# A change to a kernel

A Trainium2 kernel in Tile. Each change is traced through the code before it is run; then its result is given, and at the end why.

## The inputs

From the reference program:

~~~python
D_MODEL = 2048
BATCH = 1
SEQ = 256
DEPTH = 1
MEM_LEN = 256
RMS_EPS = 1e-6
MLSTM_HEADS = 4
MLSTM_WIDTH = D_MODEL // 2
MLSTM_V_DIM = MLSTM_WIDTH // MLSTM_HEADS
MLSTM_QK_DIM = MLSTM_V_DIM // 2
MLSTM_QK_WIDTH = MLSTM_HEADS * MLSTM_QK_DIM
MLSTM_CHUNK = 64
GATE_SOFTCAP = 15.0
RWKV_WIDTH = D_MODEL // 2
RWKV_HEAD = 64
RWKV_HEADS = RWKV_WIDTH // RWKV_HEAD
RWKV_DECAY_RANK = 64
RWKV_A_RANK = 64
RWKV_GATE_RANK = 160
RWKV_GN_EPS = 64e-5
MLSTM_COLS = (MLSTM_QK_WIDTH, MLSTM_QK_WIDTH, MLSTM_WIDTH, MLSTM_WIDTH, MLSTM_HEADS, MLSTM_HEADS)
RWKV_COLS = (RWKV_WIDTH, RWKV_WIDTH, RWKV_WIDTH, RWKV_DECAY_RANK, RWKV_A_RANK, RWKV_GATE_RANK)
MLSTM_TOTAL = sum(MLSTM_COLS)
RWKV_TOTAL = sum(RWKV_COLS)
GATE_TOTAL = 2 * D_MODEL
IN_COLS = MLSTM_TOTAL + RWKV_TOTAL + GATE_TOTAL
XATTN_HEADS = 4
XATTN_HEAD_DIM = 128
XATTN_WIDTH = XATTN_HEADS * XATTN_HEAD_DIM
D_FF = 4 * D_MODEL
CONV_WIDTH = 3
kernel_name = "hybrid_mlstm_rwkv7_gated_xattn_convffn"
~~~

## The kernel

This version passes the check below. Parts that the changes do not touch are left out, as marked.

~~~python
import math
from contextlib import ExitStack
import numpy as np
import concourse.bass as bass
import concourse.tile as tile
from concourse import mybir
F32 = mybir.dt.float32
F32R = mybir.dt.float32r
U8 = mybir.dt.uint8
AF = mybir.ActivationFunctionType
ALU = mybir.AluOpType
AX = mybir.AxisListType
P = 128
D = 2048
S = 256
# ... lines 16 to 18 left out
CAP = 15.0
DECAY = -math.exp(-0.5)
DFF = 8192
# ... lines 22 to 38 left out
NCON = _o
class Meter:
    def __init__(self, eng, fixed, per):
        self.eng, self.fixed, self.per, self.spent = eng, fixed, per, 0.0
    def __getattr__(self, name):
# ... lines 44 to 46 left out
        def call(out, *a, **k):
            n = 1
            for w in out.shape[1:]:
                n *= w
            self.spent += self.fixed + self.per * n
# ... lines 52 to 58 stand in the diff
        self.cd = self.ca = 0.0
        self.tick = 0
    def _piece(self, s):
        d0, a0 = self.dve.spent, self.act.spent
        try:
            next(s["gen"])
        except StopIteration:
            s["done"] = True
        self.cd -= self.dve.spent - d0
        self.ca -= self.act.spent - a0
        if s["done"]:
            for l in (self.bulk, self.back, self.chains):
                if s in l:
                    l.remove(s)
    def add(self, gen, chain=0, phase=0, back=False):
        s = {"gen": gen, "done": False, "gap": chain, "next": self.tick + phase}
        (self.chains if chain else self.back if back else self.bulk).append(s)
        return s
    def half(self):
        self.tick += 1
        self.cd = min(self.cd + self.RATE_D, self.CAP)
        self.ca = min(self.ca + self.RATE_A, self.CAP)
        if (self.bulk or self.back) and self.cd > 0 and self.ca > 0:
            self._piece((self.bulk or self.back)[0])
        for s in list(self.chains):
# ... lines 84 to 89 stand in the diff
                self._piece(self.bulk[0])
            elif s in self.back:
                self._piece(self.back[0])
            else:
                self._piece(s)
# ... lines 95 to 98 left out
def _layer(ctx, tc, nc, d, dbg):
    act, dve = Meter(nc.scalar, 200.0, 0.83), Meter(nc.vector, 70.0, 1.04)
# ... lines 101 to 107 stand in the diff
        return mp.tile(shape or [P, 8, S], dt, tag="U", bufs=7, name=name)
    def T2(name, shape=None, dt=F32):
        return mp.tile(shape or [P, 2, S], dt, tag="T2", bufs=6, name=name)
    def EV(name, shape=None):
        return mp.tile(shape or [P, 2, S], F32, tag="ev", bufs=1, name=name)
    def big(name, shape=None, dt=F32):
        return mp.tile(shape or [P, KD, S], dt, tag="big", bufs=2, name=name)
    def hT(name):
        return mp.tile([P, KD, S], F32R, tag="hT", bufs=2, name=name)
    def C(name, tag, shape=None, dt=F32):
        return mp.tile(shape or [P, S], dt, tag=tag, bufs=1, name=name)
    def small(name, shape, bufs=2):
        return mp.tile(shape, F32, tag="sm_" + name, bufs=bufs, name=name)
    def acc(name, shape=None):
        return pp.tile(shape or [P, 512], F32, tag="acc", bufs=4, name=name)
    def aux(name, shape=None):
        return pp.tile(shape or [P, 512], F32, tag="aux", bufs=4, name=name)
    def mm(out, lhsT, rhs, start=True, stop=True):
        pe.matmul(out, lhsT, rhs, start=start, stop=stop, skip_group_check=True)
    x0 = [U("x0"), U("x1")]
    xq = [x0[c // 4][:, c % 4 * 2:c % 4 * 2 + 2] for c in range(8)]
# ... lines 129 to 141 stand in the diff
    def ccol(n, w, o=0):
        return con[:, CC[n] + o:CC[n] + o + w]
    ident = ccol("id", 128)
# ... lines 145 to 147 left out
    ones = cp.tile([P, 1], F32, name="ones")
# ... lines 149 to 159 left out
        act.activation(hi, src, AF.Identity, scale=g)
        dve.scalar_tensor_tensor(lo, src, g, hi, op0=ALU.mult, op1=ALU.subtract)
    def bc(ap, n):
        return ap.unsqueeze(1).broadcast_to((ap.shape[0], n, ap.shape[1]))
    class Stat:
# ... lines 165 to 172 stand in the diff
            if self.n == 0:
                self.start()
                act.activation(self.acc, src, AF.Square)
            else:
                q = EV("sq")
# ... lines 178 to 200 stand in the diff
            self.src = [s for b in blocks for s in b["srcs"]]
            self.raw, self.st, self.nd, self.ns, self.nl = {}, {}, 0, 0, 0
# ... lines 203 to 209 stand in the diff
        def hi(self, upto):
# ... lines 211 to 217 stand in the diff
        def lo(self, upto):
# ... lines 219 to 225 stand in the diff
    def run():
# ... lines 227 to 233 stand in the diff
            if len(pend) >= 2:
                side.need(pend[-2])
# ... lines 236 to 238 left out
            if b["kind"] == "fm":
                banks = [b["pool"]("fm", [P, 2, S]) for _ in range((nm + 1) // 2)]
            else:
# ... lines 242 to 255 stand in the diff
                            o = banks[m // 2][:, m % 2]
                            a, c = wh[:, kj, m * P:(m + 1) * P], wl[:, kj, m * P:(m + 1) * P]
                            mm(o, a, xh, start=(first and m % 2 == 0), stop=False)
                            mm(o, a, xl, start=False, stop=False)
# ... lines 260 to 267 stand in the diff
                            mm(banks[t], a, wh[:, kj], start=first, stop=False)
# ... lines 269 to 278 stand in the diff
        return [d[name][blk, c] for c in range(d[name].shape[1])]
    hh, hl = hT("hh"), hT("hl")
    xs0 = lambda k: (hh[:, k], hl[:, k])
    st0 = Stat("st0")
    def x_piece(c):
        for j in range(2):
            split_gain(hh[:, c * 2 + j], hl[:, c * 2 + j], xq[c][:, j], pcol("mixg", c * 2 + j))
        if c == 0:
            st0.start()
            pool.tensor_mul(st0.acc, xq[c], xq[c])
        else:
            q = EV("sq")
            pool.tensor_mul(q, xq[c], xq[c])
# ... lines 292 to 301 stand in the diff
                                 op0=ALU.mult, op1=ALU.add)
    M, tasks = {}, {}
    def sm_evac(ps):
# ... lines 305 to 307 left out
        pr = EV("pr")
        dve.tensor_mul(pr, ps[0], bc(st0.rb, 2))
        wa, gl0 = C("wa", "m0"), C("gl0", "mt0")
# ... lines 311 to 313 left out
        pr = EV("pr")
        dve.tensor_mul(pr[:, 0], ps[1][:, 0], st0.rb)
        gl1 = C("gl1", "m1")
# ... lines 317 to 320 left out
        act.copy(R[0][0:4, 0], pr[32:36, 0])
        act.copy(R[0][0:4, 1], pr[64:68, 0])
# ... lines 323 to 329 stand in the diff
            for n in range(2):
                q = aux("zw")
# ... lines 332 to 334 left out
        at = U("at")
        M["at"] = at
        for p2 in range(4):
# ... lines 338 to 341 left out
            for j in range(2):
                p = p2 * 2 + j
                act.activation(at[:, p], q[:, j], AF.Sigmoid, bias=pcol("a0", p))
# ... lines 345 to 361 stand in the diff
        dve.tensor_copy(lm, lmf)
        yield
    cols = cp.tile([P, 8, 4], F32, name="cols")
    enm = cp.tile([P, 2, 4], F32, name="enm")
    CI = {(0, 0): 0, (0, 1): 1, (0, 2): 2, (0, 3): 3, (1, 2): 4, (1, 3): 5}
    def gates():
# ... lines 368 to 384 left out
        src, alt = R4[4], R4[5]
# ... lines 386 to 393 left out
        src, alt = R4[2], R4[3]
# ... lines 395 to 418 left out
        for dq in (1, 2, 3):
            for c in range(4):
                if c < dq:
# ... lines 422 to 427 stand in the diff
        for i, (v, h) in enumerate(((cl4, 0), (csr[1], 0), (csr[2], 0), (csr[3], 0), (csr[2], 1), (csr[3], 1),
# ... lines 429 to 453 left out
    def r_evac(hf):
        def gen(ps):
            if hf == 0:
                M["rr"] = U("rr")
            for g in range(2):
                pr = EV("pr")
                dve.tensor_mul(pr, ps[g], bc(st0.rb, 2))
                for j in range(2):
                    p = hf * 4 + g * 2 + j
                    shiftmix(M["rr"][:, p], pr[:, j], p)
                yield
        return gen
    def k_evac(hf):
        def gen(ps):
# ... lines 468 to 473 stand in the diff
                dve.tensor_mul(pr, ps[g], bc(st0.rb, 2))
                for j in range(2):
                    p = hf * 4 + g * 2 + j
                    shiftmix(kr[:, p, 0:S], pr[:, j], 8 + p)
                yield
# ... lines 479 to 484 stand in the diff
        KR, BK, at, lw, rr = M["KR"], M["BK"], M["at"], M["lw"], M["rr"]
        ss = slice(p0, p0 + 2)
        kt = U("kt", [P, 4, 2, S])
        k2, kk, nr, ep = (kt[:, i] for i in range(4))
        kr = BK.rearrange("p a c s t -> p a (c s t)")[:, ss, 0:S]
        f8 = lambda v: v.rearrange("p a (c t) -> p (a c) t", c=4)
        KR8, BK8 = (v[:, ss].rearrange("p a c s t -> p (a c) s t") for v in (KR, BK))
# ... lines 492 to 497 stand in the diff
            mm(q[:, j], ccol("bones", 128), nr[:, j])
# ... lines 499 to 506 left out
        act.activation(nr, nr, AF.Exp, scale=-0.5)
# ... lines 508 to 518 left out
        act.activation(nr, q, AF.Exp, scale=-1.0)
# ... lines 520 to 529 left out
        KR, BK = M["KR"], M["BK"]
# ... lines 531 to 572 left out
        yield
# ... lines 574 to 580 stand in the diff
                M["vT"] = U("vT")
            for g in range(2):
                p0 = hf * 4 + g * 2
                pr = EV("pr")
# ... lines 585 to 592 left out
    def bonus(hf):
        if hf == 0:
            M["bv"] = U("bv")
        for g in range(2):
            p0 = hf * 4 + g * 2
# ... lines 598 to 600 left out
            dve.tensor_mul(M["bv"][:, p0:p0 + 2], q, M["vT"][:, p0:p0 + 2])
            yield
# ... lines 603 to 609 stand in the diff
        bd = bc(ccol("bd", 64), 4).rearrange("p j (b s) -> p j b s", b=4)
        def lmask(l, k):
            return bc(lm[:, l, k], 4)
        def heads():
            for j in range(4):
                for e in range(2):
                    yield j, e
        ysb = None
        for c in range(4):
# ... lines 619 to 621 left out
            for j in range(4):
                pe.transpose(q[:, j], flat(BK[:, p0 + j, c]), ident)
            bkt = C("bkt", f"bkt{hf}", [P, 4, 128])
# ... lines 625 to 636 stand in the diff
            for o, src in ((m, M["CM"]), (mt, M["CT"])):
                v = src[:, :, u0:u0 + 4].rearrange("p s j -> p j s").unsqueeze(2).broadcast_to((P, 4, 4, 16))
                dve.tensor_mul(o.rearrange("p j (b s) -> p j b s", b=4), v, bd)
            uv = C("uv", f"uv{hf}", [P, 2, 4, 64])
            q = aux("vwin", [P, 4, 64])
            for j, e in heads():
                mm(q[E2[1 - e], j], vT[E2[e], p0 + j, c * 64:(c + 1) * 64], con[E2[e], e * 64:e * 64 + 64])
# ... lines 644 to 679 stand in the diff
            if c < 3:
                q2 = aux("Tn", [P, 4, 64])
# ... lines 682 to 725 left out
            for j in range(4):
                act.activation(z[:, j], q[:, j], AF.Identity, scale=pcol("lng", p0 + j), bias=pcol("lnb", p0 + j))
# ... lines 728 to 734 stand in the diff
            tasks["hb"] = side.add(hb_split(), back=True)
# ... lines 736 to 742 stand in the diff
                o = qk[:, i * 4 + g * 2:i * 4 + g * 2 + 2]
                if i == 0:
                    dve.tensor_mul(o, ps[g], bc(st0.rb, 2))
                else:
# ... lines 747 to 752 stand in the diff
                        mm(q[:, jt * 256:jt * 256 + 256 - jt * 128], qk[:, 4 + h, jt * 128:(jt + 1) * 128],
# ... lines 754 to 756 left out
        return gen
# ... lines 758 to 763 stand in the diff
            yield
        return gen
# ... lines 766 to 771 stand in the diff
            yield
            if n == 1:
                yield from mlstm()
# ... lines 775 to 812 left out
        for k2 in range(4):
# ... lines 814 to 826 left out
        for p2 in range(4):
# ... lines 828 to 831 left out
        def gen(ps):
            sg = [T2("sg") for _ in range(2)]
            M["sg", i, cb] = sg
            for g in range(2):
                dve.tensor_mul(sg[g], ps[g], bc(st0.rb, 2))
                act.activation(sg[g], sg[g], AF.Sigmoid)
                yield
# ... lines 839 to 857 left out
    def y_evac(b, st, key, gname):
        def gen(ps):
# ... lines 860 to 898 stand in the diff
        block("fm", W("w_in", 4 + hf), xs0, v_evac(hf))
    def drain_bulk():
# ... lines 901 to 907 stand in the diff
        o1 = block("tm", W("w_in", 10 + n), xs0, o_evac(n))
    def need_hb():
        for hf in range(2):
            side.need(tasks[hf])
        side.need(tasks["hb"])
    sty = Stat("sty")
    stm = Stat("stm", "ysb0")
    def mem_prep():
        M["mh"], M["ml"] = hT("mh"), hT("ml")
        ts = []
        for c in range(10):
# ... lines 919 to 921 left out
            if c >= 2:
# ... lines 923 to 926 left out
                stm.add(t)
# ... lines 928 to 949 stand in the diff
            sp.dma_start(M["xr"][i], d["x"][:, i * 8:i * 8 + 8])
# ... lines 951 to 954 left out
    for b in range(4):
        block("fm", W("w_mo", b), mo_xs, y_evac(b, sty, "z1", "postg"),
              before=load_x if b == 1 else None)
    stx = Stat("stx")
# ... lines 959 to 1010 stand in the diff
            q = aux("xo", [P, 2, S])
# ... lines 1012 to 1041 stand in the diff
            n = len(M["ac"])
            M["ac"].append(big("ac") if n < 2 else U("ac"))
        return M["ac"][k // 16][:, k % 16] if k < 32 else M["ac"][2 + (k - 32) // 8][:, (k - 32) % 8]
    def fu_evac(b):
        def gen(ps):
            us = [C("us", f"gr{g}", [P, 2, S]) for g in range(2)]
            tt = [[C("tg", f"m{j}") for j in range(2)], [C("tu", f"mt{j}") for j in range(2)]]
# ... lines 1049 to 1053 left out
            def taps(i):
                for j in range(2):
                    f = i * 64 + b * 2 + j
                    o, u = tt[i][j], us[i][:, j]
                    dve.scalar_tensor_tensor(o[:, 1:S], u[:, 0:S - 1], cv[:, 1, f:f + 1], o[:, 1:S],
# ... lines 1059 to 1064 stand in the diff
            dve.tensor_mul(us[1], ps[1], bc(stf.rb, 2))
            yield
# ... lines 1067 to 1072 left out
            yield
            for j in range(2):
# ... lines 1075 to 1083 stand in the diff
    def asplit(k):
        if k not in M["as"]:
            n = k // 2
            a = C("ah", AT[n % 2], [P, 2, S], F32R)
            b_ = C("al", AT[2 + n % 2], [P, 2, S], F32R)
            for j in range(2):
                split(a[:, j], b_[:, j], actile((k + j) % 64))
                M["as"][k + j] = (a[:, j], b_[:, j])
        return M["as"][k]
# ... lines 1093 to 1132 stand in the diff
    k, n = w.shape
# ... lines 1134 to 1137 left out
def constants():
    con = np.zeros((P, NCON), np.float32)
    i = np.arange(P)
    con[:, CC["id"]:CC["id"] + 128] = np.eye(P)
    same = (i[:, None] // 64) == (i[None] // 64)
# ... lines 1143 to 1167 left out
    put("xpostg", _ptile(f["xattn_post_norm"][0]))
    put("fpostg", _ptile(f["ffn_post_norm"][0]))
    put("mixg", _ptile(f["mix_pre_norm"][0]))
    put("xg", _ptile(f["xattn_pre_norm"][0]))
    put("mg", _ptile(f["mem_norm"][0]))
    put("fg", _ptile(f["ffn_pre_norm"][0]))
# ... lines 1174 to 1177 left out
    put("kk", _ptile(f["rwkv_k_k"][0]))
# ... lines 1179 to 1202 left out
    fu = f["ffn_w_up"][0].reshape(D, 2, 32, 256).transpose(0, 2, 1, 3).reshape(D, 2 * DFF)
# ... lines 1204 to 1219 left out
~~~

## The check

Each version is built for the chip and then run in the instruction-level simulator with its race detector on. The run must end, and the outputs must be finite and agree with the reference within bounds. A version can fail by a data race, a semaphore race, a deadlock, NaN or inf, wrong values, a read of memory that it has not written, or a refusal by the build. The simulator fills memory that was never written with NaN and refuses most reads of bytes that still belong to an earlier tile. Tile gives a tile its slot at its first write; tiles of one tag take their slots in the order in which the code first writes them, while other ready work may be reordered; a deadlock over slots is found when the kernel is built.

## Change 1, to the kernel above

~~~diff
--- before.py
+++ after.py
@@ -52,7 +52,7 @@
             return f(out, *a, **k)
         return call
 class Spread:
-    RATE_D, RATE_A, CAP = 720.0, 820.0, 1400.0
+    RATE_D, RATE_A, CAP = 600.0, 820.0, 1200.0
     def __init__(self, act, dve):
         self.act, self.dve = act, dve
         self.bulk, self.back, self.chains = [], [], []
@@ -84,6 +84,9 @@
             if self.tick >= s["next"] and self.cd > -700 and self.ca > -700:
                 self._piece(s)
                 s["next"] = self.tick + s["gap"]
+    def until(self, s, ready):
+        while not ready():
+            self._piece(s)
     def need(self, s):
         while s and not s["done"]:
             if s in self.bulk:
@@ -101,7 +104,7 @@
     pool, pe, sp = nc.gpsimd, nc.tensor, nc.sync
     side = Spread(act, dve)
     cp = ctx.enter_context(tc.tile_pool(name="cp", bufs=1))
-    wp = ctx.enter_context(tc.tile_pool(name="wp", bufs=3))
+    wp = ctx.enter_context(tc.tile_pool(name="wp", bufs=4))
     mp = ctx.enter_context(tc.tile_pool(name="mp", bufs=1))
     pp = ctx.enter_context(tc.tile_pool(name="pp", bufs=4, space=bass.MemoryType.PSUM))
     def U(name, shape=None, dt=F32):
@@ -129,13 +132,7 @@
     par = cp.tile([P, NPAR], F32, name="par")
     act.dma_start(par, d["par"])
     con = cp.tile([P, NCON], F32, name="con")
-    act.dma_start(con, d["con"])
     up = U("up", [P, 2, 1024])
-    gup = U("gup", [P, 2, 1024])
-    act.dma_start(up[0:65, 0], d["w_up"])
-    act.dma_start(up[64:128, 1], d["a_up"])
-    act.dma_start(gup[:, 0], d["g_up"][0:128])
-    act.dma_start(gup[0:32, 1], d["g_up"][128:160])
     lm = cp.tile([P, 2, 2, 64], U8, name="lm")
     def pcol(n, i=0, w=1):
         return par[:, PC[n] + i:PC[n] + i + w]
@@ -165,8 +162,8 @@
         def __init__(self, name, tag=None):
             self.name, self.tag = name, tag or "ysb1"
             self.rc = cp.tile([P, 2], F32, name=name + "_c")
-            self.rb = cp.tile([P, S], F32, tag="strb", bufs=2, name=name + "_b")
             self.n = 0
+            self.done = False
         def start(self):
             self.acc = C(self.name, self.tag, [P, 2, S])
         def add(self, src, eng=None):
@@ -178,23 +175,45 @@
                 act.activation(q, src, AF.Square)
                 (eng or dve).tensor_add(self.acc, self.acc, q)
             self.n += 1
-        def finish(self, ps=None):
-            ps = ps or aux
-            q = ps("st", [P, 2])
-            for t in range(2):
-                for j in range(2):
-                    mm(q[:, t:t + 1], self.acc[:, j, t * P:(t + 1) * P], ones, start=(j == 0), stop=(j == 1))
+        def fold(self):
+            dve.tensor_add(self.acc[:, 0], self.acc[:, 0], self.acc[:, 1])
+            self.parts = [self.acc[:, 0]]
+        def last(self, src, tag):
+            self.fold()
+            q = C("sql", tag, [P, 2, S])
+            act.activation(q, src, AF.Square)
+            self.parts += [q[:, 0], q[:, 1]]
+        def column(self):
+            q = aux("st", [P, 2])
+            for i, v in enumerate(self.parts):
+                for t in range(2):
+                    mm(q[:, t:t + 1], v[:, t * P:(t + 1) * P], ones, start=(i == 0 and t == 0),
+                       stop=(i == len(self.parts) - 1))
             rstd_of(self.rc, q, D)
-            yield
-            q = ps("stb", [P, S])
+            self.done = True
+        def row(self):
+            q = aux("stb", [P, S])
             for t in range(2):
                 mm(q[:, t * P:(t + 1) * P], self.rc[:, t:t + 1].broadcast_to((P, P)), ident)
-            dve.tensor_copy(self.rb, q)
+            return q
+        def column_of_sums(self, n=1):
+            self.fold()
+            for _ in range(n):
+                yield
+            self.column()
+            self.done = False
+            for _ in range(n):
+                yield
+            self.done = True
+        def finish(self, n=2):
+            yield from self.column_of_sums(n)
+            self.rb = cp.tile([P, S], F32, tag="strb", bufs=2, name=self.name + "_b")
+            dve.tensor_copy(self.rb, self.row())
             yield
     blocks = []
-    def block(kind, srcs, xs, evac, before=None, cols=512, pool_=None, pre=None):
+    def block(kind, srcs, xs, evac, before=None, cols=512, pool_=None, pre=None, bankwise=False, tail=0):
         blocks.append(dict(kind=kind, srcs=srcs, xs=xs, evac=evac, before=before, cols=cols,
-                           pool=pool_ or acc, pre=pre, task=None))
+                           pool=pool_ or acc, pre=pre, task=None, bankwise=bankwise, tail=tail))
         return blocks[-1]
     class Feed:
         def __init__(self):
@@ -203,7 +222,7 @@
         def dma(self, upto):
             while self.nd <= min(upto, len(self.src) - 1):
                 s = self.src[self.nd]
-                r = wp.tile(list(s.shape), F32, tag="raw", bufs=3, name="raw")
+                r = wp.tile(list(s.shape), F32, tag="raw", bufs=2, name="raw")
                 sp.dma_start(r, s)
                 self.raw[self.nd] = r
                 self.nd += 1
@@ -211,7 +230,7 @@
             while self.ns <= min(upto, len(self.src) - 1):
                 self.dma(self.ns)
                 r = self.raw[self.ns]
-                wh = wp.tile(list(r.shape), F32R, tag="wh", bufs=3, name="wh")
+                wh = wp.tile(list(r.shape), F32R, tag="wh", bufs=4, name="wh")
                 nc.scalar.copy(wh, r)
                 self.st[self.ns] = [wh, None]
                 self.ns += 1
@@ -219,7 +238,7 @@
             self.hi(upto)
             while self.nl <= min(upto, len(self.src) - 1):
                 r = self.raw.pop(self.nl)
-                wl = wp.tile(list(r.shape), F32R, tag="wl", bufs=3, name="wl")
+                wl = wp.tile(list(r.shape), F32R, tag="wl", bufs=4, name="wl")
                 nc.vector.tensor_sub(wl, r, self.st[self.nl][0])
                 self.st[self.nl][1] = wl
                 self.nl += 1
@@ -227,7 +246,7 @@
         feed = Feed()
         for c in range(8):
             sp.dma_start(xq[c], d["x"][:, c * 2:c * 2 + 2])
-            feed.dma(min(c, 2))
+            feed.dma(min(c, 1))
         i = 0
         pend = []
         for b in blocks:
@@ -242,14 +261,20 @@
                 banks = [b["pool"]("tm") for _ in range(2)]
             nk = sum(s.shape[1] for s in b["srcs"])
             k = 0
+            nt = len(b["srcs"]) if b["bankwise"] else b["tail"]
+            if nt:
+                b["srcs"], tail = b["srcs"][:-nt], b["srcs"][-nt:]
             for ci, s in enumerate(b["srcs"]):
                 if b["pre"]:
                     b["pre"](ci, feed)
                 feed.lo(i + 1)
-                feed.hi(i + 2)
+                side.half()
+                ahead = b["xs"](k)
+                feed.lo(i + 3)
+                feed.dma(i + 5)
                 wh, wl = feed.st.pop(i)
                 for kj in range(s.shape[1]):
-                    xh, xl = b["xs"](k)
+                    xh, xl = b["xs"](k) if kj else ahead
                     first, last = k == 0, k == nk - 1
                     if b["kind"] == "fm":
                         for m in range(nm):
@@ -260,8 +285,6 @@
                             mm(o, c, xh, start=False, stop=last)
                             if nm == 8 and m == 3:
                                 side.half()
-                                feed.lo(i + 2)
-                                feed.dma(i + 5)
                     else:
                         for t in range(2):
                             a, e = xh[:, t * P:(t + 1) * P], xl[:, t * P:(t + 1) * P]
@@ -269,10 +292,30 @@
                             mm(banks[t], e, wh[:, kj], start=False, stop=False)
                             mm(banks[t], a, wl[:, kj], start=False, stop=last)
                     k += 1
-                    side.half()
-                    feed.lo(i + 2)
-                    feed.dma(i + 5)
+                    if kj + 1 < s.shape[1]:
+                        side.half()
                 i += 1
+            if nt:
+                feed.lo(i + nt - 1)
+                steps = []
+                for s in tail:
+                    w = feed.st.pop(i)
+                    for kj in range(s.shape[1]):
+                        steps.append((w[0][:, kj], w[1][:, kj]) + tuple(b["xs"](k)))
+                        k += 1
+                    i += 1
+                for g, o in enumerate(banks):
+                    for si, (wh, wl, xh, xl) in enumerate(steps):
+                        for m in range(2):
+                            c = slice((g * 2 + m) * P, (g * 2 + m + 1) * P)
+                            mm(o[:, m], wh[:, c], xh, start=(b["bankwise"] and si == 0 and m == 0), stop=False)
+                            mm(o[:, m], wh[:, c], xl, start=False, stop=False)
+                            mm(o[:, m], wl[:, c], xh, start=False, stop=si == len(steps) - 1)
+                        if si % 2:
+                            side.half()
+                    if g == 0:
+                        feed.lo(i + 1)
+                feed.dma(i + 3)
             b["task"] = side.add(b["evac"](banks))
             pend.append(b["task"])
     def W(name, blk):
@@ -292,10 +335,18 @@
             pool.tensor_add(st0.acc, st0.acc, q)
     def pre_sm(ci, feed):
         if ci == 0:
-            x_piece(0)
-            feed.lo(0)
-        if ci + 1 < 8:
-            x_piece(ci + 1)
+            for c in range(3):
+                x_piece(c)
+                feed.lo(c)
+        if ci + 3 < 8:
+            x_piece(ci + 3)
+        if ci == 4:
+            sp.dma_start(con, d["con"])
+    def pre_r0(ci, feed):
+        if ci == 0:
+            sp.dma_start(up[0:65, 0], d["w_up"])
+        if ci == 1:
+            sp.dma_start(up[64:128, 1], d["a_up"])
     def shiftmix(out, pr, mi, rows=slice(0, P)):
         dve.tensor_scalar(out[rows], pr[rows], om[rows, mi:mi + 1], None, op0=ALU.mult)
         dve.scalar_tensor_tensor(out[rows, 1:S], pr[rows, 0:S - 1], pcol("mu", mi)[rows], out[rows, 1:S],
@@ -323,7 +374,9 @@
         tw = C("tw", "mt1")
         act.activation(tw[0:64], wa[0:64], AF.Tanh)
         pool.memset(tw[64:65], 1.0)
-        yield
+        side.add(sm_rest(tw, wa, gl0, gl1), back=True)
+        yield
+    def sm_rest(tw, wa, gl0, gl1):
         lw = U("lw", [P, 2, 1024])
         M["lw"] = lw
         for t in range(2):
@@ -345,17 +398,19 @@
             yield
         act.activation(gl0, gl0, AF.Sigmoid)
         act.activation(gl1[0:32], gl1[0:32], AF.Sigmoid)
-        gT = U("gT")
-        M["gT"] = gT
+        M["gl"] = gl0, gl1
+        yield from lmask_load()
+    def gate():
+        gl0, gl1 = M["gl"]
+        gT = M["gT"] = U("gT")
         for p2 in range(4):
+            w = M["gup"][p2]
             q = aux("zg", [P, 2, S])
             for j in range(2):
-                p = p2 * 2 + j
-                mm(q[:, j], gup[:, 0, p * P:(p + 1) * P], gl0, stop=False)
-                mm(q[:, j], gup[0:32, 1, p * P:(p + 1) * P], gl1[0:32], start=False)
+                mm(q[:, j], w[:, 0, j * P:(j + 1) * P], gl0, stop=False)
+                mm(q[:, j], w[0:32, 1, j * P:(j + 1) * P], gl1[0:32], start=False)
             act.copy(gT[:, p2 * 2:p2 * 2 + 2], q)
             yield
-        yield from lmask_load()
     def lmask_load():
         lmf = C("lmf", "bkt0", [P, 2, 2, 64])
         act.dma_start(lmf, d["lm"])
@@ -422,6 +477,8 @@
                     dve.tensor_scalar(csr[dq][:, c], cl4[:, c], wsum[:, c, dq:dq + 1], None, op0=ALU.add)
                 elif c < 2 * (dq // 2) + 2:
                     pool.tensor_copy(csr[dq][:, c], cl4[:, c])
+            yield
+        for _ in range(4):
             yield
         fl = lambda v: v.rearrange("p c t -> p (c t)")
         q8 = aux("gcol", [P, 8, 4])
@@ -468,6 +525,12 @@
             if hf == 0:
                 M["KR"] = big("KR", [P, 8, 4, 2, 64])
                 M["BK"] = big("BK", [P, 8, 4, 2, 64])
+            else:
+                side.need(tasks["gates"])
+                M["gup"] = [T2("gup") for _ in range(4)]
+                for p2, w in enumerate(M["gup"]):
+                    sp.dma_start(w[:, 0], d["g_up"][0:128, p2 * 256:p2 * 256 + 256])
+                    sp.dma_start(w[0:32, 1], d["g_up"][128:160, p2 * 256:p2 * 256 + 256])
             kr = M["BK"].rearrange("p a c s t -> p a (c s t)")
             for g in range(2):
                 pr = EV("pr")
@@ -479,6 +542,7 @@
             for g in range(2):
                 tasks["k"] = side.add(k_group(hf * 4 + g * 2), back=True)
             if hf == 1:
+                side.add(gate(), back=True)
                 side.add(inverses(), back=True)
         return gen
     def k_group(p0):
@@ -492,6 +556,7 @@
         for j in range(2):
             act.activation(kk[:, j], kr[:, j], AF.Identity, scale=pcol("kk", p0 + j))
         act.activation(nr, kk, AF.Square)
+        yield
         yield
         q = aux("ssk", [P, 2, S])
         for j in range(2):
@@ -574,7 +639,7 @@
     def start_rwkv():
         for hf in range(2):
             if M.get("inv") and ("v", hf) in M and hf not in tasks:
-                tasks[hf] = side.add(rwkv(hf), chain=2, phase=hf)
+                tasks[hf] = side.add(rwkv(hf), chain=3, phase=hf)
     def v_evac(hf):
         def gen(ps):
             if hf == 0:
@@ -603,7 +668,7 @@
     E2 = [slice(0, 64), slice(64, 128)]
     T = [cp.tile([P, 4, 64], F32, name=f"T{hf}") for hf in range(2)]
     def rwkv(hf):
-        KR, BK, vT, gT = M["KR"], M["BK"], M["vT"], M["gT"]
+        KR, BK, vT = M["KR"], M["BK"], M["vT"]
         sm, im = ccol("sm", 64), ccol("im", 64)
         p0 = hf * 4
         flat = lambda ap: ap.rearrange("p a t -> p (a t)")
@@ -625,12 +690,12 @@
             act.copy(bkt, q)
             gr = C("gr", f"gr{hf}", [P, 2, 4, 64])
             ab = C("ab", f"ab{hf}", [P, 2, 4, 64])
+            qs = [aux("gram", [P, 4, 128]) for _ in range(2)]
+            for j, e in heads():
+                mm(qs[e][:, j], flat(BK[E2[e], p0 + j, c]), flat(KR[E2[e], p0 + j, c]))
             for e in range(2):
-                q = aux("gram", [P, 4, 128])
-                for j in range(4):
-                    mm(q[:, j], flat(BK[E2[e], p0 + j, c]), flat(KR[E2[e], p0 + j, c]))
-                dve.tensor_mul(ab[:, e], q[:, :, 0:64], bc(sm, 4))
-                dve.tensor_mul(gr[:, e], q[:, :, 64:128], bc(im, 4))
+                dve.tensor_mul(ab[:, e], qs[e][:, :, 0:64], bc(sm, 4))
+                dve.tensor_mul(gr[:, e], qs[e][:, :, 64:128], bc(im, 4))
                 yield
             m, mt = C("m", f"m{hf}", [P, 4, 64]), C("mt", f"mt{hf}", [P, 4, 64])
             u0 = hf * 16 + c * 4
@@ -644,36 +709,41 @@
             for e in range(2):
                 act.copy(uv[E2[1 - e], e], q[E2[1 - e]])
             yield
-            xs_ = C("xs", f"xs{hf}", [P, 4, 64])
             for l in range(2):
                 q = aux("lv1", [P, 4, 64])
                 for j, e in heads():
                     mm(q[E2[e], j], ab[E2[e], e, j], m[E2[e], j])
-                t1 = C("t1", f"t1{hf}", [P, 4, 64])
-                act.copy(t1, q)
                 if l == 0:
+                    t1 = [uv[E2[e], e] for e in range(2)]
+                    act.copy(t1[0], q[E2[0]])
+                    dve.tensor_copy(t1[1], q[E2[1]])
+                else:
+                    act.copy(m, q)
+                    t1 = [m[E2[e]] for e in range(2)]
                     q = aux("X", [P, 4, 64])
                     for j, e in heads():
                         mm(q[E2[e], j], ab[E2[1 - e], e, j], uv[E2[1 - e], e, j])
-                    act.copy(xs_, q)
-                elif c:
-                    q = aux("X0", [P, 4, 64])
-                    for j, e in heads():
-                        mm(q[E2[e], j], KR[E2[e], p0 + j, c, 0], T[hf][E2[e], j])
-                    dve.tensor_add(xs_, xs_, q)
+                    for e in range(2):
+                        act.copy(uv[E2[e], e], q[E2[e]])
+                    if c:
+                        q = aux("X0", [P, 4, 64])
+                        for j, e in heads():
+                            mm(q[E2[e], j], KR[E2[e], p0 + j, c, 0], T[hf][E2[e], j])
+                        for e in range(2):
+                            dve.tensor_add(uv[E2[e], e], uv[E2[e], e], q[E2[e]])
                 yield
                 q = aux("lv2", [P, 2, 4, 64])
                 for j, e in heads():
                     if l == 0:
-                        mm(q[E2[e], 0, j], mt[E2[e], j], t1[E2[e], j])
-                    mm(q[E2[e], 1, j], t1[E2[e], j], mt[E2[e], j])
+                        mm(q[E2[e], 0, j], mt[E2[e], j], t1[e][:, j])
+                    mm(q[E2[e], 1, j], t1[e][:, j], mt[E2[e], j])
                 if l == 0:
                     dve.copy_predicated(m, lmask(l, 0), q[:, 0])
                 dve.copy_predicated(mt, lmask(l, 1), q[:, 1])
                 yield
             q = aux("U", [P, 4, 64])
             for j, e in heads():
-                mm(q[E2[e], j], mt[E2[e], j], xs_[E2[e], j])
+                mm(q[E2[e], j], mt[E2[e], j], uv[E2[e], e, j])
             act.copy(uv[E2[0], 0], q[E2[0]])
             dve.tensor_copy(uv[E2[1], 1], q[E2[1]])
             yield
@@ -728,7 +798,7 @@
             yield
             bvs = bv[:, p0:p0 + 4, tt * P:(tt + 1) * P]
             dve.tensor_add(bvs, bvs, z)
-            dve.tensor_mul(bvs, bvs, gT[:, p0:p0 + 4, tt * P:(tt + 1) * P])
+            dve.tensor_mul(bvs, bvs, M["gT"][:, p0:p0 + 4, tt * P:(tt + 1) * P])
             yield
         M["r", hf] = True
         if ("r", 1 - hf) in M:
@@ -736,7 +806,6 @@
     def q_evac(i):
         def gen(ps):
             if i == 0:
-                side.need(tasks["k"])
                 M["qk"] = U("qk")
             qk = M["qk"]
             for g in range(2):
@@ -747,6 +816,7 @@
                     dve.scalar_tensor_tensor(o, ps[g], 128 ** -0.5, bc(st0.rb, 2), op0=ALU.mult, op1=ALU.mult)
                 yield
             if i == 1:
+                side.need(tasks["gates"])
                 for h in range(4):
                     q = aux("sc", [P, 384])
                     for jt in range(2):
@@ -758,6 +828,7 @@
     def vm_evac(n):
         def gen(ps):
             if n == 0:
+                side.need(tasks["k"])
                 M["vm"] = U("vm", [P, 2, 1024])
             for t in range(2):
                 act.activation(M["vm"][:, t, n * 512:(n + 1) * 512], ps[t], AF.Copy, scale=st0.rc[:, t:t + 1])
@@ -766,6 +837,7 @@
     def o_evac(n):
         def gen(ps):
             if n == 0:
+                side.need(tasks["bon", 1])
                 M["so"] = U("so", [P, 2, 1024])
             for t in range(2):
                 act.activation(M["so"][:, t, n * 512:(n + 1) * 512], ps[t], AF.Sigmoid, scale=st0.rc[:, t:t + 1])
@@ -860,39 +932,90 @@
             if b == 0:
                 M[key] = [U("z0"), U("z1")]
             z = M[key][b // 2]
+            late = b == 3 and key == "z2"
+            if late:
+                st.add(ps[0])
+                st.last(ps[1], "gr0")
+                st.column()
             for g in range(2):
-                st.add(ps[g])
+                if not late:
+                    st.add(ps[g])
                 for j in range(2):
                     m = (b % 2) * 4 + g * 2 + j
                     act.activation(z[:, m], ps[g][:, j], AF.Copy, scale=pcol(gname, b * 4 + g * 2 + j))
-                yield
+                if g or not late:
+                    yield
+            if b == 3 and not late:
+                yield from st.column_of_sums()
         return gen
-    def residual(st, key, st2, hi, lo, gname, eng):
-        yield from st.finish()
-        z, xr = M[key], M["xr"]
-        def part(v, k2):
-            return v[k2 // 4][:, (k2 % 4) * 2:(k2 % 4) * 2 + 2]
-        for i in range(10):
-            if i < 8:
-                a = part(z, i)
-                dve.tensor_mul(a, a, bc(st.rb, 2))
-                eng.tensor_add(part(xr, i), part(xr, i), a)
-            if 1 <= i < 9:
-                for j in range(2):
-                    act.activation(hi[:, i * 2 - 2 + j], part(xr, i - 1)[:, j], AF.Identity, scale=pcol(gname, i * 2 - 2 + j))
-            if i >= 2:
-                for j in range(2):
-                    k = i * 2 - 4 + j
-                    dve.scalar_tensor_tensor(lo[:, k], part(xr, i - 2)[:, j], pcol(gname, k), hi[:, k],
+    def part(v, k2):
+        return v[k2 // 4][:, (k2 % 4) * 2:(k2 % 4) * 2 + 2]
+    class Residual:
+        def __init__(self, st, key, st2, hi, lo, gname, early):
+            self.a = (st, key, hi, lo, gname)
+            self.early, self.stats = early, None
+            self.st2, self.ready = st2, 0
+            self.task = side.add(self.run(), chain=2 if early else 0)
+        def run(self):
+            st, key, hi, lo, gname = self.a
+            z, xr = M[key], M["xr"]
+            for _ in range(10):
+                if st.done:
+                    break
+                yield
+            while not st.done:
+                side._piece(side.bulk[0])
+            rb = st.row()
+            def parts(i, js=(0, 1)):
+                for j in js:
+                    k = i * 2 + j
+                    act.activation(hi[:, k], part(xr, i)[:, j], AF.Identity, scale=pcol(gname, k))
+                for j in js:
+                    k = i * 2 + j
+                    dve.scalar_tensor_tensor(lo[:, k], part(xr, i)[:, j], pcol(gname, k), hi[:, k],
                                              op0=ALU.mult, op1=ALU.subtract)
-            yield
-        for k2 in range(8):
-            st2.add(part(xr, k2))
-            yield
-        yield from st2.finish()
+                self.ready = i + 1
+            if self.early:
+                yield
+            for i in range(8):
+                a, x = part(z, i), part(xr, i)
+                if i:
+                    dve.tensor_mul(a, a, bc(rb, 2))
+                    pool.tensor_add(x, x, a)
+                    if i > 1:
+                        parts(i - 1)
+                else:
+                    for j in range(2):
+                        dve.tensor_mul(a[:, j], a[:, j], rb)
+                        dve.tensor_add(x[:, j], x[:, j], a[:, j])
+                        parts(0, (j,))
+                if i > 1 and self.early:
+                    self.st2.add(part(xr, i - 2), pool)
+                yield
+            parts(7)
+            self.stats = side.add(self.squares(6 if self.early else 0), chain=1)
+            yield
+        def squares(self, i0):
+            for i in range(i0, 8):
+                self.st2.add(part(M["xr"], i), pool)
+                yield
+            for _ in range(2 if self.early else 4):
+                yield
+            yield from self.st2.finish(2 if self.early else 3)
+        def wait(self, n):
+            for _ in range(n):
+                if self.stats and self.stats["done"]:
+                    break
+                yield
+            side.need(self.task)
+            side.need(self.stats)
+        def tile(self, k):
+            n = min(k // 2 + 3, 8)
+            side.until(self.task, lambda: self.ready >= n)
+            return self.a[2][:, k], self.a[3][:, k]
     block("fm", [d["w_sm"][c] for c in range(8)], xs0, sm_evac, cols=384, pre=pre_sm)
     for hf in range(2):
-        block("fm", W("w_in", hf), xs0, r_evac(hf))
+        block("fm", W("w_in", hf), xs0, r_evac(hf), pre=pre_r0 if hf == 0 else None)
     for hf in range(2):
         block("fm", W("w_in", 2 + hf), xs0, k_evac(hf))
     for hf in range(2):
@@ -901,7 +1024,7 @@
         while side.bulk:
             side._piece(side.bulk[0])
     block("fm", W("w_in", 6), xs0, q_evac(0))
-    block("fm", W("w_in", 7), xs0, q_evac(1), before=lambda: [side.need(tasks[n]) for n in ("gates", ("bon", 0), ("bon", 1))])
+    block("fm", W("w_in", 7), xs0, q_evac(1), )
     for n in range(2):
         block("tm", W("w_in", 8 + n), xs0, vm_evac(n))
     for n in range(2):
@@ -928,22 +1051,21 @@
             yield
         yield from stm.finish()
     def start_mem():
-        tasks["mem"] = side.add(mem_prep(), chain=4)
+        tasks["mem"] = side.add(mem_prep(), chain=3)
     def gated(i, cb, before):
         xs = lambda k: (M[("ha", "hb")[i]][0][:, k], M[("ha", "hb")[i]][1][:, k])
         return block("fm", W("w_br", i * 4 + cb), xs, br_evac(i, cb), before=before)
-    NF = 2
+    AHEAD = 2
     for i in range(2):
-        for cb in range(4 + NF):
+        for cb in range(4 + AHEAD):
+            if cb >= AHEAD:
+                before = None
+                if cb == AHEAD:
+                    before = need_hb if i else lambda: side.need(o1["task"])
+                br = gated(i, cb - AHEAD, before)
             if cb < 4:
                 block("fm", W("w_in", 12 + i * 4 + cb), xs0, gate_evac(i, cb))
-            if cb >= NF:
-                before = None
-                if cb == NF:
-                    before = need_hb if i else lambda: side.need(o1["task"])
-                elif i and cb == 4:
-                    before = start_mem
-                br = gated(i, cb - NF, before)
+    br["before"] = start_mem
     def load_x():
         M["xr"] = [U("xr0"), U("xr1")]
         for i in range(2):
@@ -959,52 +1081,61 @@
     mxs = lambda k: (M["mh"][:, k], M["ml"][:, k])
     def start_res1():
         side.need(tasks["mem"])
-        drain_bulk()
         M["qh"] = big("qh", dt=F32R), big("ql", dt=F32R)
-        side.add(residual(sty, "z1", stx, M["qh"][0], M["qh"][1], "xg", nc.gpsimd))
+        M["res"] = Residual(sty, "z1", stx, M["qh"][0], M["qh"][1], "xg", True)
     def kx_evac(ps):
         M["kT"] = [T2("kT") for _ in range(2)]
         for g in range(2):
             dve.tensor_mul(M["kT"][g], ps[g], bc(stm.rb, 2))
         yield
     def qx_evac(ps):
+        yield from M["res"].wait(8)
         M["qT"] = [T2("qT") for _ in range(2)]
         for g in range(2):
             dve.tensor_mul(M["qT"][g], ps[g], bc(stx.rb, 2))
             yield
-        yield from softmax()
+        tasks["sm"] = side.add(stagger([softmax(h) for h in range(4)]), chain=1)
     def vx_evac(ps):
         M["xv"] = [C("xv", f"bkt{t}", [P, 512]) for t in range(2)]
         for t in range(2):
             act.activation(M["xv"][t], ps[t], AF.Copy, scale=stm.rc[:, t:t + 1])
         yield
-    def softmax():
+    def stagger(gens):
+        live, left = [], list(gens)
+        while live or left:
+            if left:
+                live.append(left.pop(0))
+            for g in list(live):
+                try:
+                    next(g)
+                except StopIteration:
+                    live.remove(g)
+            yield
+    def softmax(h):
         sc = 128 ** -0.5
         qT, kT = M["qT"], M["kT"]
-        M["pT"] = []
-        for h in range(4):
-            q = aux("xsc", [P, 2, S])
-            for t in range(2):
-                mm(q[:, t], qT[h // 2][:, h % 2, t * P:(t + 1) * P], kT[h // 2][:, h % 2])
-            mx = small("mx", [P, 2])
-            dve.tensor_reduce(mx, q, axis=AX.X, op=ALU.max)
-            dve.tensor_scalar(mx, mx, -sc, None, op0=ALU.mult)
-            pr = C("pr", f"gr{h % 2}", [P, 2, S])
-            ps_ = small("psum", [P, 2])
-            for t in range(2):
-                act.activation(pr[:, t], q[:, t], AF.Exp, scale=sc, bias=mx[:, t:t + 1], accum_out=ps_[:, t:t + 1])
-            dve.reciprocal(ps_, ps_)
-            for t in range(2):
-                dve.tensor_scalar(pr[:, t], pr[:, t], ps_[:, t:t + 1], None, op0=ALU.mult)
-            yield
-            q = aux("xpT", [P, 2, S])
-            for t in range(2):
-                for mt in range(2):
-                    pe.transpose(q[:, mt, t * P:(t + 1) * P], pr[:, t, mt * P:(mt + 1) * P], ident)
-            pT = C("pT", ("uv0", "uv1", "ab0", "ab1")[h], [P, 2, S])
-            dve.tensor_copy(pT, q)
-            M["pT"].append(pT)
-            yield
+        q = aux("xsc", [P, 2, S])
+        for t in range(2):
+            mm(q[:, t], qT[h // 2][:, h % 2, t * P:(t + 1) * P], kT[h // 2][:, h % 2])
+        mx = small("mx", [P, 2])
+        dve.tensor_reduce(mx, q, axis=AX.X, op=ALU.max)
+        dve.tensor_scalar(mx, mx, -sc, None, op0=ALU.mult)
+        yield
+        pr = C("pr", f"gr{h % 2}", [P, 2, S])
+        ps_ = small("psum", [P, 2])
+        for t in range(2):
+            act.activation(pr[:, t], q[:, t], AF.Exp, scale=sc, bias=mx[:, t:t + 1], accum_out=ps_[:, t:t + 1])
+        dve.reciprocal(ps_, ps_)
+        for t in range(2):
+            dve.tensor_scalar(pr[:, t], pr[:, t], ps_[:, t:t + 1], None, op0=ALU.mult)
+        yield
+        q = aux("xpT", [P, 2, S])
+        for t in range(2):
+            for mt in range(2):
+                pe.transpose(q[:, mt, t * P:(t + 1) * P], pr[:, t, mt * P:(mt + 1) * P], ident)
+        M["pT", h] = C("pT", ("uv0", "uv1", "ab0", "ab1")[h], [P, 2, S])
+        dve.tensor_copy(M["pT", h], q)
+        yield
     def xo():
         M["oT"] = U("oT", [P, 2, 4, S], F32R)
         for h2 in range(2):
@@ -1012,30 +1143,26 @@
             for j in range(2):
                 h = h2 * 2 + j
                 for mt in range(2):
-                    mm(q[:, j], M["xv"][mt][:, h * P:(h + 1) * P], M["pT"][h][:, mt], start=(mt == 0), stop=(mt == 1))
+                    mm(q[:, j], M["xv"][mt][:, h * P:(h + 1) * P], M["pT", h][:, mt], start=(mt == 0), stop=(mt == 1))
             split(M["oT"][:, 0, h2 * 2:h2 * 2 + 2], M["oT"][:, 1, h2 * 2:h2 * 2 + 2], q)
             yield
     block("fm", W("w_xk", 0), mxs, kx_evac, before=start_res1)
-    block("fm", W("w_xq", 0), lambda k: (M["qh"][0][:, k], M["qh"][1][:, k]), qx_evac, before=drain_bulk)
-    block("tm", W("w_xv", 0), mxs, vx_evac)
+    block("fm", W("w_xq", 0), lambda k: M["res"].tile(k), qx_evac)
+    xv = block("tm", W("w_xv", 0), mxs, vx_evac)
     st3 = Stat("st3")
     def need_o():
-        drain_bulk()
-        s = side.add(xo())
-        side.need(s)
+        side.need(tasks["sm"])
+        side.need(xv["task"])
+        side.need(side.add(xo()))
     for b in range(4):
-        block("fm", W("w_xo", b), lambda k: (M["oT"][:, 0, k], M["oT"][:, 1, k]), y_evac(b, st3, "z2", "xpostg"),
-              before=need_o if b == 0 else None)
+        xo3 = block("fm", W("w_xo", b), lambda k: (M["oT"][:, 0, k], M["oT"][:, 1, k]), y_evac(b, st3, "z2", "xpostg"),
+              before=need_o if b == 0 else None, bankwise=b == 3)
     stf = Stat("stf")
     def start_ffn():
         M["cv"] = C("cv", "ysb0", [P, 4, P])
         act.dma_start(M["cv"], d["conv"])
-        drain_bulk()
-        M["fh"], M["fl"] = hT("fh"), hT("fl")
-        r = residual(st3, "z2", stf, M["fh"], M["fl"], "fg", nc.gpsimd)
-        for _ in range(12):
-            next(r)
-        side.add(r)
+        side.need(xo3["task"])
+        M["res"] = Residual(st3, "z2", stf, hT("fh"), hT("fl"), "fg", False)
     M["ac"] = []
     def actile(k):
         while len(M["ac"]) <= (k // 16 if k < 32 else 2 + (k - 32) // 8):
@@ -1059,6 +1186,8 @@
                                              op0=ALU.mult, op1=ALU.add)
                     dve.scalar_tensor_tensor(o[:, 2:S], u[:, 0:S - 2], cv[:, 0, f:f + 1], o[:, 2:S],
                                              op0=ALU.mult, op1=ALU.add)
+            if b == 0:
+                yield from M["res"].wait(30)
             dve.tensor_mul(us[0], ps[0], bc(stf.rb, 2))
             yield
             base(0)
@@ -1075,9 +1204,16 @@
                 dve.tensor_mul(actile(b * 2 + j), tt[0][j], tt[1][j])
             yield
         return gen
+    def fu_xs(b):
+        def xs(k):
+            if b == 31 and k == 12:
+                asplit(0)
+                asplit(2)
+            return M["res"].tile(k)
+        return xs
     for b in range(32):
-        block("fm", W("w_fu", b), lambda k: (M["fh"][:, k], M["fl"][:, k]), fu_evac(b),
-              before=start_ffn if b == 0 else None)
+        fu = block("fm", W("w_fu", b), fu_xs(b), fu_evac(b),
+              before=start_ffn if b == 0 else None, pool_=aux if b == 2 else acc)
     sto = Stat("sto")
     AT = ["ab0", "ab1", "uv0", "uv1"]
     M["as"] = {}
@@ -1093,40 +1229,50 @@
     def ax(n):
         def xs(k):
             kk = n * 64 + k
+            if kk == 58:
+                side.need(fu["task"])
             if k % 2 == 0:
                 asplit(kk)
                 if kk + 2 < 128 and (k < 62 or n == 0):
                     asplit(kk + 2)
             return M["as"].pop(kk)
         return xs
-    def fd_evac0(ps):
-        M["z3"] = U("z3")
-        for g in range(4):
-            sto.add(ps[g])
-            for j in range(2):
-                act.activation(M["z3"][:, g * 2 + j], ps[g][:, j], AF.Copy, scale=pcol("fpostg", g * 2 + j))
-            yield
-    def fd_evac1(ps):
-        for g in range(4):
-            sto.add(ps[g])
-        yield from sto.finish(acc)
-        xr = M["xr"]
-        for g in range(4):
-            s2 = slice(g * 2, g * 2 + 2)
-            t = T2("ot")
-            for j in range(2):
-                dve.scalar_tensor_tensor(t[:, j], ps[g][:, j], pcol("fpostg", 8 + g * 2 + j), sto.rb,
-                                         op0=ALU.mult, op1=ALU.mult)
-            pool.tensor_add(xr[1][:, s2], xr[1][:, s2], t)
-            sp.dma_start(d["out"][:, 8 + g * 2:10 + g * 2], xr[1][:, s2])
-            a = M["z3"][:, s2]
-            dve.tensor_mul(a, a, bc(sto.rb, 2))
-            dve.tensor_add(xr[0][:, s2], xr[0][:, s2], a)
-            act.dma_start(d["out"][:, g * 2:g * 2 + 2], xr[0][:, s2])
-            yield
+    def fd_evac(n):
+        def gen(ps):
+            z = M["z3", n] = U("z3")
+            for g in range(4):
+                if n == 0 or g < 3:
+                    sto.add(ps[g])
+                else:
+                    sto.last(ps[3], "gr0")
+                    sto.column()
+                for j in range(2):
+                    act.activation(z[:, g * 2 + j], ps[g][:, j], AF.Copy, scale=pcol("fpostg", n * 8 + g * 2 + j))
+                if n == 0:
+                    yield
+            if n == 0:
+                return
+            rb, rs = sto.row(), cp.tile([P, S], F32, tag="strb", bufs=2, name="rs")
+            act.copy(rs, rb)
+            todo = ((dve, [(0, 2), (2, 2), (6, 2), (8, 2), (12, 2), (15, 1)]), (pool, [(4, 2), (10, 2), (14, 1)]))
+            for eng, units in todo:
+                def tiles(v, u):
+                    return v[u[0] // 8][:, u[0] % 8:u[0] % 8 + u[1]]
+                def scale(u):
+                    a = tiles([M["z3", 0], z], u)
+                    eng.tensor_mul(a, a, bc(rs if eng is pool else rb, u[1]))
+                scale(units[0])
+                for i, u in enumerate(units):
+                    if i + 1 < len(units):
+                        scale(units[i + 1])
+                    x = tiles(M["xr"], u)
+                    eng.tensor_add(x, x, tiles([M["z3", 0], z], u))
+                    (act if eng is pool else sp).dma_start(d["out"][:, u[0]:u[0] + u[1]], x)
+            yield
+        return gen
     for n in range(2):
-        block("fm", W("w_fd", n), ax(n), (fd_evac0, fd_evac1)[n], cols=1024, pool_=aux if n else acc,
-              before=drain_bulk)
+        block("fm", W("w_fd", n), ax(n), fd_evac(n), cols=1024, pool_=acc if n else aux,
+              tail=2 if n else 0)
     run()
     drain_bulk()
 def _blocks(w, cols):
~~~

### Trace

1. Hunks in order.
- `Spread` rates, new `until`: emission pacing only.
- `wp`: `raw` bufs 3→2, `wh` and `wl` 3→4.
- `con` load moves to `pre_sm`, `up` loads to `pre_r0`. `gup` becomes four `T2` tiles loaded in `k_evac(1)`.
- `Stat`: `fold`, `last`, `column`, `row`; `rb` is created in `finish` (tag `strb`, 2 slots).
- `run`: new feed distances, `ahead`, `bankwise` and `tail` paths.
- `sm_rest` and `gate` split off; `gT` (tag U) is created in `gate`.
- `rwkv`: two `gram` banks, `t1`/`xs_` folded into `uv` and `m`, chain 3.
- Waits moved: `tasks["k"]`, `"gates"`, `("bon",1)`.
- `y_evac` late path; `Residual` holds `rb` in an aux bank.
- Gated loop reordered, `start_mem` moved, softmax staggered.
- `fu` block 2 on aux; `w_fd` pools swapped; new `fd_evac`.

2. Feed slots. Can `raw` with 2 slots deadlock? Chunk i emits `lo(i+3)`, then `dma(i+5)`: raws i+4 and i+5 are live, each waiting on raws already consumed. `wh` i..i+3 fill four slots, and wh(i+3) waits on matmuls of chunk i-1, already emitted. Tail with nt sources starting at i: `lo(i+nt-1)` fits for nt ≤ 4. After the tail `i` is advanced, and `feed.lo(i + 1)` at g == 0 writes two more `wh`. For `w_xo` K is 512, four k-tiles, with two per source as in `w_sm` (16 tiles, 8 sources), so nt = 2: four slots exactly. If they waited on later-bank matmuls, ACT would stall only until TensorE finishes, and those matmuls need no later ACT work. For `w_fd` 1 the sources are at their end, so `min` caps it. No cycle.

3. Space. Raw, wh and wl share shapes: 9 slots become 10. A slot is [P,2,512] or [P,1,1024] fp32, 4 KiB. Removed tags `xs0/1`, `t10/1` free 4 × 1 KiB. The net change is about zero.

4. `con` readers. The DMA is emitted at `pre_sm` ci == 4. Before it only `x_piece` runs, using `par`. `ident` is first read in `st0.finish`, after the block; that call is in left-out lines 305–307. `x_piece`: 0,1,2 and 3 at ci 0, up to 7 at ci 4, each ahead of `xs0(k)`. `up` is written during block r0 chunks 0 and 1. `sm_rest` is added as back from `sm_evac`, which runs in halves after the sm block. `pre_r0(1)` comes after two halves of r0, whereas `st0.finish` alone yields five times before `sm_rest` exists. The load is emitted first.

5. `Stat.column` flags. `start=(i == 0 and t == 0)`: one start for two columns of one bank. The Trainium skill, "PSUM — Partial Sum Buffer", gives this idiom: the first start clears the bank's bits, column 1 then overwrites, later parts add. All 128 partitions, disjoint columns. Correct. Bankwise path: start at `si == 0 and m == 0` per bank, the same idiom. Tail path for `w_fd` 1: start came in the main loop at k == 0, the tail continues with start False. `fold` adds the two halves of `acc`, so the sum over D is unchanged; `last` adds the final pair's squares as parts.

6. `gram` hunk. `heads()` alternates e=0 (rows 0–63) and e=1 (rows 64–127) into `qs[0]` and `qs[1]`, separate live tiles and so separate banks. No row-tile collision.

7. `lv1` at l == 0: `act.copy(t1[0], q[E2[0]])` and `dve.tensor_copy(t1[1], q[E2[1]])` read different quadrants of one bank, and Tile orders them. `t1` lands in `uv[E2[e], e]`, while v sits in `uv[E2[1-e], e]`: disjoint. `lv2` at l == 0 reads `t1`; X is written there only at l == 1, afterwards. At l == 1 `act.copy(m, q)` overwrites `m` after `lv1` read it; `m` is not updated at l == 1, and the printed lines read it no more. `U` reads `uv[E2[e], e]`, then overwrites it through PSUM. `lv1`, `X`, `X0` use three aux slots, each consumed at once. Values match the old flow.

8. `gT` slot in tag U (7). Live at `gate`: x0, x1 are freed after the splits; `up` is freed after `sm_rest`. The U tiles around it are lw, at, rr, kt, pw, gT, vT, and later bv, qk. `gate` is queued behind the k groups in FIFO back order, so kt is done before gT is written. The `need(tasks["k"])` moved from `q_evac(0)` to `vm_evac(0)`. At qk creation the worst set is lw, at, rr, vT, kt, pw, qk: seven. With k groups done, lw and at may free (readers left out), giving rr, vT, gT, bv, pw, vm, then `so` after the bonus frees rr: seven. Whether it closes depends on omitted last reads. `M["gT"]` exists before rwkv reads it: `inverses` follows `gate` in back and sets `inv`.

9. `gup` in T2 (6 slots): four tiles after `need(tasks["gates"])` releases the `R` tiles; `sg` tiles come only at `gate_evac`, much later. With AHEAD = 2 the branch now precedes the gate block, so at most two pairs of `sg` exist. Fine. Generator re-entry: `need` inside a bulk piece would raise if the needed task sat in bulk behind the running one. `gates` is added from `sm_evac` (left out) and `k`, `bon` are back tasks or earlier ones.

10. `Residual` 1. `sty.done` is set by `column_of_sums` in the last `w_mo` evac, which is in bulk. `rb` holds one aux bank while `w_xk` and `w_xq` use acc; `stm` is finished by `need(tasks["mem"])`. `tile(k)` waits for `ready ≥ min(k//2+3, 8)`; `parts(7)` sets 8 before the final yield, so `until` never steps a finished generator. Early squares: parts 0–5 at i=2..7, then 6,7. Part i-2 was updated earlier. `stx.acc` shares `ysb1` with `sty.acc`, last read in `column` before. `pool` touches only SBUF here.

11. `qx_evac` waits on stats before `stx.rb`. `strb` slots: st0, stm, stx, stf, rs. stx takes st0's slot. stf takes stm's slot, whose reader `kx_evac` is long past. rs takes stx's. `st0.rb` is last read by the final `gate_evac`, ahead of the last branches. `vx_evac` reads `stm.rc`, a tile named per stat.

12. Stagger. Tick 1: h0 scores. Tick 2: h0 exp, h1 scores. Tick 3: h0 transposes, h1 exp, h2 scores. Tick 4: h1 transposes, h2 writes `gr0` after h0's reads at tick 3. `mx` h2 reuses h0's slot, read at tick 2. All `pT` are written by tick 6. `tasks["sm"]` exists at `need_o` if `need(pend[-2])`, which is qx, precedes `before`; the passing `drain_bulk` style gives no proof, and the call site is left out.

13. `Residual` 2 and `fu`. `need(xo3["task"])` sets `st3.done`. `fu_evac(0)` waits holding acc banks; block 1 takes the other two; block 2 takes two aux banks after `need(pend[-2])` finishes evac 0, stats included. `asplit(0)` at b=31, k=12 reads early `ac` tiles; `ax` pops 0, 1 and finds 2 present. At kk=58, `asplit(60)` needs fu 30, and 62, 63 need fu 31, forced by `need(fu["task"])`. Earlier evacs are forced by `pend[-2]`. `w_fd` 0 uses four aux banks, `w_fd` 1 four acc banks; `fd_evac(0)` is stepped by halves during block 1 and frees aux for `column` and `row`.

14. Final units: DVE 0–3, 6–9, 12, 13, 15; pool 4, 5, 10, 11, 14. All 16, none crossing 8. Pool reads `rs` in SBUF, DVE reads `rb` as its single PSUM input. The split at (k + j) % 64 for n=1 repeats correctly.

15. No certain fault. The riskiest new access is aux `rb` held across pieces, closed by acc-only blocks meanwhile, then the U count of step 8, at its limit. Forecast: a pass, with a slot deadlock the main alternative.

Verdict before the run: it passes the check (chance of passing: 62 in 100).

### Result

The version passed the check.

## Why change 1 passed

A near version failed with a data race:

~~~text
PsumBankConflict: PSUM bank conflict (core 0): PE WRITE(X_3892) and the earlier PE WRITE(X_3892) both use PSUM bank 7, partitions 0-31, and nothing orders them: the earlier instruction is PE instruction #2475 and engine PE is only synchronized with PE instructions through #2432. PSUM collision: two Tensor Engine matmuls from different row tiles (stationary operands at SBUF partitions 0 and 64, tiling mode 64x64) write the same PSUM bank quadrant (partitions 0-63 and 0-63) without ordering. The PE array runs different row tiles of one tiling mode concurrently; on trn2 this is NRT error 1004 (PSUM_COLLISION) at 4 or more fp32 columns per matmul and silently wrong sums at 1-2 columns.
[cut]
~~~

From that version to this one:

~~~diff
--- before.py
+++ after.py
@@ -723,9 +723,13 @@
                     q = aux("X", [P, 4, 64])
                     for j, e in heads():
-                        if c:
-                            mm(q[E2[e], j], KR[E2[e], p0 + j, c, 0], T[hf][E2[e], j], stop=False)
-                        mm(q[E2[e], j], ab[E2[1 - e], e, j], uv[E2[1 - e], e, j], start=(c == 0))
-                    act.copy(uv[E2[0], 0], q[E2[0]])
-                    dve.tensor_copy(uv[E2[1], 1], q[E2[1]])
+                        mm(q[E2[e], j], ab[E2[1 - e], e, j], uv[E2[1 - e], e, j])
+                    for e in range(2):
+                        act.copy(uv[E2[e], e], q[E2[e]])
+                    if c:
+                        q = aux("X0", [P, 4, 64])
+                        for j, e in heads():
+                            mm(q[E2[e], j], KR[E2[e], p0 + j, c, 0], T[hf][E2[e], j])
+                        for e in range(2):
+                            dve.tensor_add(uv[E2[e], e], uv[E2[e], e], q[E2[e]])
                 yield
                 q = aux("lv2", [P, 2, 4, 64])
~~~

The fragile place is `X`/`X0` in `rwkv`. Both products land on output partitions `E2[e]`, but their stationary operands differ. `ab[E2[1 - e], e, j]` starts in the other half, while `KR[E2[e], p0 + j, c, 0]` starts in the same half.

The near version accumulated both in the one tile `X`. For e = 0, row tiles 0 and 64 then wrote partitions 0-63 of one bank. That matches the message: both writes are `X_3892`, with operands at partitions 0 and 64.

The rule comes from the message and from the Trainium skill, "PSUM — Partial Sum Buffer": TensorE writes from different row tiles of one tiling mode into one bank × quadrant collide, and program order on the engine does not protect them.

The checked version gives the second product its own tile, `q = aux("X0", [P, 4, 64])`, and joins the two in SBUF with `dve.tensor_add(uv[E2[e], e], uv[E2[e], e], q[E2[e]])`. Each quadrant of each tile has one row tile as writer. The original kernel was protected by the same two tiles.

The sources differ in reach. The message and the skill's measurement speak of bank × quadrant, but the vendor text quoted there forbids different row tiles in one bank at all. `X` and `X0` each still hold both row tiles, in different quadrants. On the chip this is not run.

The trace in hindsight. No step decided it. Step 6 tested row tiles for `gram`; step 7 only counted slots for `X` and `X0`, and step 15 ranked other risks first.

False steps:
- Step 2, "writes two more `wh`": with its own nt = 2, the previous chunk's `feed.lo(i + 3)` already covered one, so one more.
- Step 7, "read it no more": `lv2` reads `m` at l == 1 through `t1`.
- Step 8, "frees rr: seven": vT, gT, bv, pw, vm, so make six.

Steps 2, 3, 4, 8, 9 and 12 rested on left-out lines or guessed shapes. The result settles the U slots, the space and `tasks["sm"]`.

To carry over. When a change merges or regroups 64-row matmuls into PSUM tiles, list for each output quadrant the start partition of every stationary operand that writes it. Two row tiles of one tiling mode on one bank × quadrant collide without ordering, even inside one accumulation group.
